# A change to a kernel

A Trainium2 kernel in raw Bass. Each change is traced through the code before it is run; then its result is given, and at the end why.

## The inputs

From the reference program:

~~~python
D_MODEL = 1024
BATCH = 1
SEQ = 256
DEPTH = 2
N_MIXERS = 2
N_SSM_LAYERS = (DEPTH + 1) // 2
N_ATTN_LAYERS = DEPTH // 2
RMS_EPS = 1e-6
SSM_GROUP = 16
SSM_GROUPS = D_MODEL // SSM_GROUP
SSM_STATE = 64
STEP_MIN = 1e-3
STEP_MAX = 1e-1
ATTN_HEAD_DIM = 64
ATTN_HEADS = D_MODEL // ATTN_HEAD_DIM
DILATED_GROUPS = ((128, 1), (512, 4), (2048, 16))
N_DIL_GROUPS = len(DILATED_GROUPS)
QKV_COLS = N_DIL_GROUPS * 3 * ATTN_HEADS * ATTN_HEAD_DIM
ATTN_BLOCK = 128
ROPE_THETA = 10000.0
PEER_HEADS = 8
PEER_N_KEYS = 128
PEER_N_EXPERTS = PEER_N_KEYS * PEER_N_KEYS
PEER_KEY_DIM = 256
PEER_HALF = PEER_KEY_DIM // 2
PEER_TOPK = 16
PEER_CHUNK = 128
kernel_name = "hybrid_s5_dilated_attn_peer"
_drawn_inputs = setup_inputs
def setup_inputs(seed: int = 0) -> dict:
    key = jax.random.key(seed)
    ks = jax.random.split(key, 20)
    f32 = jnp.float32
    nrm = jax.random.normal
    nA, nB = N_SSM_LAYERS, N_ATTN_LAYERS
    G, P, H = SSM_GROUPS, SSM_STATE, SSM_GROUP
    x = nrm(ks[0], (BATCH, SEQ, D_MODEL), f32)
    norm_mix = 1.0 + 0.02 * nrm(ks[1], (DEPTH, D_MODEL), f32)
    norm_ffn = 1.0 + 0.02 * nrm(ks[2], (DEPTH, D_MODEL), f32)
    norm_final = 1.0 + 0.02 * nrm(ks[3], (D_MODEL,), f32)
    s5_lam_re = -0.5 + 0.01 * nrm(ks[4], (nA, G, P), f32)
    s5_lam_im = jnp.pi * jnp.arange(P, dtype=f32) + 0.01 * nrm(ks[5], (nA, G, P), f32)
    s5_log_step = jax.random.uniform(ks[6], (nA, G), f32,
                                     minval=math.log(STEP_MIN), maxval=math.log(STEP_MAX))
    s5_b_re = nrm(ks[7], (nA, G, P, H), f32) * (2 * H) ** -0.5
    s5_b_im = nrm(ks[8], (nA, G, P, H), f32) * (2 * H) ** -0.5
    s5_c_re = nrm(ks[9], (nA, G, H, P), f32) * (2 * P) ** -0.5
    s5_c_im = nrm(ks[10], (nA, G, H, P), f32) * (2 * P) ** -0.5
    s5_d = nrm(ks[11], (nA, D_MODEL), f32)
    s5_w_glu = nrm(ks[12], (nA, D_MODEL, 2 * D_MODEL), f32) * D_MODEL ** -0.5
    attn_w_qkv = nrm(ks[13], (nB, D_MODEL, QKV_COLS), f32) * D_MODEL ** -0.5
    attn_w_o = nrm(ks[14], (nB, ATTN_HEADS * ATTN_HEAD_DIM, D_MODEL), f32) * (
        ATTN_HEADS * ATTN_HEAD_DIM) ** -0.5
    peer_w_q = nrm(ks[15], (DEPTH, D_MODEL, PEER_HEADS * PEER_KEY_DIM), f32) * D_MODEL ** -0.5
    peer_sub_keys = nrm(ks[16], (DEPTH, PEER_HEADS, 2, PEER_N_KEYS, PEER_HALF), f32) * PEER_HALF ** -0.5
    peer_u = nrm(ks[17], (DEPTH, PEER_N_EXPERTS, D_MODEL), f32) * D_MODEL ** -0.5
    peer_v = nrm(ks[18], (DEPTH, PEER_N_EXPERTS, D_MODEL), f32) * PEER_HEADS ** -0.5
    return {"x": x, "norm_mix": norm_mix, "norm_ffn": norm_ffn, "norm_final": norm_final,
            "s5_lam_re": s5_lam_re, "s5_lam_im": s5_lam_im, "s5_log_step": s5_log_step,
            "s5_b_re": s5_b_re, "s5_b_im": s5_b_im, "s5_c_re": s5_c_re, "s5_c_im": s5_c_im,
            "s5_d": s5_d, "s5_w_glu": s5_w_glu, "attn_w_qkv": attn_w_qkv, "attn_w_o": attn_w_o,
            "peer_w_q": peer_w_q, "peer_sub_keys": peer_sub_keys, "peer_u": peer_u,
            "peer_v": peer_v}
def setup_inputs(seed=0):
    import zlib
    import numpy as np
    out = dict(_drawn_inputs(seed))
    spreads = {}
    factors = {}
    for name, (base, spread) in spreads.items():
        noise = np.random.default_rng([zlib.crc32(name.encode()), seed]).standard_normal(out[name].shape)
        drawn = base * np.exp(spread * noise) if base else spread * noise
        out[name] = __import__('jax').numpy.asarray(drawn.astype(out[name].dtype))
    for name, factor in factors.items():
        out[name] = (out[name] * factor).astype(out[name].dtype)
    return out
~~~

## The kernel

This version passes the check below. Parts that the changes do not touch are left out, as marked.

~~~python
from contextlib import ExitStack
import numpy as np
import concourse.bass as bass
from concourse import mybir
F32 = mybir.dt.float32
U32 = mybir.dt.uint32
ALU = mybir.AluOpType
ACT = mybir.ActivationFunctionType
AX = mybir.AxisListType
P = 128
D = 1024
SEQ = 256
NC = SEQ // P
KT = D // P
EPS = 1e-6
GROUPS, STATE, GH = 64, 64, 16
PAIRS = GROUPS // 2
PPT = PAIRS // KT
HEADS, DH = 16, 64
DILATED = ((128, 1), (512, 4), (2048, 16))
NG = len(DILATED)
PH, NKEYS, TOPK = 8, 128, 16
QUARTERS = 4
QH, QHP = PH // QUARTERS, 2 * PH // QUARTERS
QSTEPS = QH * TOPK
HP = 2 * PH
STEPS = PH * TOPK
RING = 8
PAIRS_G = STEPS // 2
QUAD = 4
TG = P // QUAD
QUADS = STEPS // QUAD
QPQ = QUADS // QUARTERS
BLOCK = 512
NH = HEADS // 2
NEG = -3.0e38
MASKED = -8.0e30
TWO_PI = 6.283185
HALF_PI = 1.5707963
ROUND = 12582912.0
GLU, WQ0, ITEMS0 = 0, 4, 8
QKV, WO, WQ1, ITEMS1 = 0, 18, 20, 24
C_ID, C_RAMP, C_IOTA, C_COS, C_SIN, C_REP, C_ALL = 0, 128, 256, 272, 400, 528, 656
M_AT = (0, NG * P)
M_ALL = NG * P + NG * 2 * P
A_WORDS = 15872
def item(layer, c, i):
    return (ITEMS0 * c if layer == 0 else NC * ITEMS0 + ITEMS1 * c) + i - WQ0
def norm_event(layer, c, ffn):
    return 4 * layer + 2 * c + ffn
def build(nc, x, gains, lam, b_in, c_out, d_skip, w_glu, w_qkv, w_o, w_q, keys, experts, consts,
          masks, out):
    ctx = ExitStack()
    with ctx:
        def sb(name, shape, dt=F32):
            return ctx.enter_context(nc.sbuf_tensor(name, shape, dt))
        def sem(name):
            return ctx.enter_context(nc.semaphore(name))
        X = sb("X", [P, NC, D])
        H = sb("H", [P, D])
        Hrep = sb("Hrep", [P, QUAD, D])
        hT = sb("hT", [P, KT, P])
        gT = sb("gT", [P, KT, P])
# ... lines 64 to 67 left out
        con = sb("con", [P, C_ALL])
        sel = sb("sel", [P, 2, QSTEPS])
        lay = sb("lay", [P, NC, 2, QUAD, QUADS])
        rows = lay[:, :, 0].bitcast(U32)
        dots = sb("dots", [P, 2, 2])
        gelus = sb("gelus", [P, 2, 2])
        S = sb("S", [P, 2, 2, TG])
        zs = sb("zs", [P, 3, PAIRS])
        stat = sb("stat", [P, 8])
        half_pi = sb("half_pi", [P, 1])
        mx = sb("mx", [P, NC * HEADS])
        nmx = sb("nmx", [P, NC * HEADS])
        den = sb("den", [P, NC * HEADS])
        rden = sb("rden", [P, NC * HEADS])
        skip = sb("skip", [P, KT])
        ps = ctx.enter_context(nc.psum_tensor("ps", [P, 8, 512], F32))
# ... lines 84 to 86 left out
        rep = con[:, C_REP:C_REP + P]
        own = con[:, C_REP:C_REP + TG]
        def banks(a, b):
            return ps[:, a:b, :].rearrange("p b n -> p (b n)")
        def view(t, at, *shape):
            n = int(np.prod(shape))
            v = t[:, at:at + n]
            if len(shape) == 2:
                v = v.rearrange("p (a b) -> p a b", a=shape[0])
            if len(shape) == 3:
                v = v.rearrange("p (a b c) -> p a b c", a=shape[0], b=shape[1])
            return v
        def spread(ap, axis, shape):
            return ap.unsqueeze(axis).to_broadcast(shape)
        cosT = view(area, 0, PAIRS, P)
        sinT = view(area, 4096, PAIRS, P)
        WB = view(area, 8192, KT, 2, P)
        CW = view(area, 10240, PAIRS, 2, 32)
# ... lines 105 to 108 left out
        ZR = [view(hflat, 1024 * i, PPT, P) for i in range(2)]
        ZI = [view(hflat, 1024 * i + 512, PPT, P) for i in range(2)]
# ... lines 111 to 121 left out
        EQ = view(area, 15360, QSTEPS, TOPK)
# ... lines 123 to 131 left out
        grec = view(qs, 418, QH)
        keyj = view(qs, 420, QSTEPS)
        gex = view(qs, 452, QH, TOPK)
        K0 = view(area, 0, NG, 8, P)
# ... lines 136 to 138 left out
        QT = view(area, 9216, NG, 4, P)
        RA = view(area, 10752, BLOCK)
        RB = view(area, 11264, BLOCK)
        RR = [view(area, 11776 + BLOCK * i, BLOCK) for i in range(2)]
        SS = [view(area, 10752 + 768 * i, 768) for i in range(2)]
        PT = [view(area, 12288 + 768 * i, 768) for i in range(2)]
        mask = view(area, 13824, 2 * NG * P)
        O = view(area, 14592, D)
        ring = view(ringmem, 0, RING, 2 * D)
        x_in = [sem(f"x_in{c}") for c in range(NC)]
        con_in = sem("con_in")
        lam_in = sem("lam_in")
# ... lines 151 to 194 left out
        sel_ready = sem("sel_ready")
        idx_ready = sem("idx_ready")
        h_spread = sem("h_spread")
        hrep_ready = sem("hrep_ready")
        landed = [sem(f"landed{i}") for i in range(RING)]
        dots_ready = sem("dots_ready")
        gelu_ready = sem("gelu_ready")
        gated = sem("gated")
        s_ready = sem("s_ready")
        v_pe = sem("v_pe")
        peer_done = sem("peer_done")
        acc_roped = sem("acc_roped")
# ... lines 207 to 224 left out
        class Gather:
            def __init__(self, slot):
                self.slot, self.done = slot, 0
            def at(self, phase, n):
                if phase is None:
                    return
                end = STEPS * phase + 2 * min(n, PAIRS_G)
                while self.done < end:
                    self.slot(self.done)
                    self.done += 1
        TOPK_PARTS = 4
        S5_AT, S5_K = 14, 4
        GLU_AT, NORM1_AT, WQ_AT = 46, 51, 54
        QKV_AT = 6
        HEADS_AT = (17, 17)
        HEAD_TICKS = (2, 1)
        HALF_AT = (17, 21)
        WO_AT = (40, 49)
        @block.sync
        def _(sp):
# ... lines 245 to 273 left out
            def next_gain(e, n):
                sp.wait_ge(normed, e)
                sp.dma_start(gain[:, :], gains[n:n + 1, :].to_broadcast([P, D])).then_inc(gain_in, 16)
            def load_keys(phase, ready, count):
                sp.wait_ge(ready, count)
                sp.dma_start(keysT, keys[phase // NC]).then_inc(keys_in, 16)
            for i in range(4):
                sp.dma_start(wglu[i].rearrange("p k n -> p (k n)"), w_glu[i]).then_inc(glu_in[i], 16)
# ... lines 282 to 291 left out
            weights(0, 1, 6, 8)
            for c in range(NC):
                next_gain(4 + 2 * c, 2)
                weights(1, c, 0, 2)
                next_gain(5 + 2 * c, 3)
                weights(1, c, 2, 8)
                sp.wait_ge(idx_ready, QUARTERS * (2 + c))
                n = NG * P * (c + 1)
                sp.dma_start(mask[:, 0:n], masks[:, M_AT[c]:M_AT[c] + n]).then_inc(mask_in, 16)
# ... lines 301 to 303 left out
            next_gain(8, 4)
            for c in range(NC):
                sp.wait_ge(out_ready, c + 1)
                sp.dma_start(out[c * P:(c + 1) * P, :], H[:, :]).then_inc(out_done, 16)
            sp.wait_ge(out_done, 16 * NC)
        @block.tensor
        def _(pe):
            def slot(s):
                u, second = divmod(s, 2)
                if not second:
                    return
                phase, at = divmod(s, STEPS)
                n, j = divmod(at, QUAD)
                pe.wait_ge(s_ready, u + 1)
                if n == 0 and phase:
                    pe.wait_ge(peer_done, phase)
                for half in range(2):
                    for i in range(2):
                        t = j - 1 + i
                        last = pe.matmul(ps[TG * t:TG * (t + 1), half, :], S[:, u % 2, i, :],
                                         ring[:, (2 * u + i) % RING, D + half * 512:D + (half + 1) * 512],
                                         start=(n == 0), stop=(n == QUADS - 1), skip_group_check=True)
                last.then_inc(v_pe, 1)
            g = Gather(slot)
            def spread_h(phase, to=(2, 3)):
                pe.wait_ge(normed, norm_event(phase // NC, phase % NC, 1) + 1)
                for u in range(2 * QUAD):
                    j, half = divmod(u, 2)
                    rows_j = slice(TG * j, TG * (j + 1))
                    if u >= len(to):
                        pe.wait_ge(hrep_ready, 2 * QUAD * phase + u - len(to) + 1)
                    pe.matmul(ps[:, to[u % len(to)], :], rep[rows_j, :], H[rows_j, half * 512:(half + 1) * 512],
                              start=True, stop=True, skip_group_check=True).then_inc(h_spread, 1)
            def turn(src, event):
                pe.wait_ge(normed, event + 1)
                for k in range(KT):
                    last = pe.transpose(ps[:, 2 + k // 4, (k % 4) * P:(k % 4 + 1) * P],
                                        src[:, k * P:(k + 1) * P], ident)
                last.then_inc(turned, 1)
            def project(n, bank, act):
                pe.wait_ge(w_in[n % 2], 16 * (n // 2 + 1))
                for k in range(KT):
                    last = pe.matmul(ps[:, bank, :], act[:, k, :], wt[:, n % 2, k, :], start=(k == 0),
                                     stop=(k == KT - 1))
                last.then_inc(w_used, 1)
            def project_turned(n, bank):
                pe.wait_ge(w_in[n % 2], 16 * (n // 2 + 1))
                for k in range(KT):
                    for m in range(4):
                        last = pe.matmul(ps[:, bank, m * P:(m + 1) * P], wt[:, n % 2, k, m * P:(m + 1) * P],
                                         hT[:, k, :], start=(k == 0 and m == 0), stop=(k == KT - 1),
                                         skip_group_check=True)
                last.then_inc(w_used, 1)
            def peer_scores(gphase, layer, c, at_norm, at_wq):
                e, ph = norm_event(layer, c, 1), NC * layer + c
                g.at(gphase, at_norm + 2)
                turn(H, e)
                for i in range(QUARTERS + 1):
                    g.at(gphase, at_wq + i)
                    if i == 0:
                        pe.wait_ge(hT_ready, e + 1)
                    if i < QUARTERS:
                        project_turned(item(layer, c, (WQ0, WQ1)[layer] + i), 4 + i)
                    if i == 1:
                        pe.wait_ge(keys_in, 16 * (ph + 1))
                    if i >= 1:
                        pe.wait_ge(q_copied, QUARTERS * ph + i)
                        for m in range(QHP):
                            hp = QHP * (i - 1) + m
# ... lines 373 to 376 left out
            def s5_bu(c, k):
                u = KT * c + k
                if k >= 1:
                    pe.wait_ge(bu_used, u)
                for r in range(2):
                    for q in range(PPT):
                        quad = slice(32 * q, 32 * (q + 1))
                        last = pe.matmul(ps[:, 4 + q, r * P:(r + 1) * P], WB[quad, k, r, :],
                                         hT[quad, k, :], start=True, stop=True, skip_group_check=True)
                last.then_inc(bu_ready, 1)
# ... lines 387 to 419 left out
            def glu_rest(k):
                return pe.matmul(ps[:, 4, 0:P], gT[:, k, :], wglu[1][:, k, 384:512], start=(k == 0),
                                 stop=(k == KT - 1), skip_group_check=True)
            def first_scores():
# ... lines 424 to 426 left out
                def score(i):
                    pe.wait_ge(q_copied, i + 1)
                    for m in range(QHP):
                        last = pe.matmul(ps[:, 4 + i, m * P:(m + 1) * P], qT[:, i % 2, m, :],
                                         keysT[:, QHP * i + m, :], start=True, stop=True,
                                         skip_group_check=True)
                    last.then_inc(score_done, 1)
# ... lines 434 to 436 left out
                spread_h(0, (0, 1, 2, 3))
                for i in range(1, QUARTERS + 1):
                    if i < QUARTERS:
                        project_turned(item(0, 0, WQ0 + i), 4 + i)
                    if i >= 2:
                        score(i - 1)
            def layer0(gphase, c):
# ... lines 444 to 449 left out
                else:
                    pe.wait_ge(idx_ready, QUARTERS)
                s5_bu(c, 0)
                for k in range(KT):
# ... lines 454 to 473 left out
            def attn_turn(n):
                m = 2 * (n // 3) + n % 3
                pe.wait_ge(roped, m + 1)
                if m >= 2:
                    pe.wait_ge(qk_copied, m - 1)
                for j in range(4):
                    last = pe.transpose(ps[:, 4 + m % 2, j * P:(j + 1) * P],
                                        RR[m % 2][:, j * P:(j + 1) * P], ident)
                last.then_inc(qk_turned, 1)
# ... lines 483 to 489 left out
                        at = (1 - c) * 512 * (u % 2) + (gr * (c + 1) + kb) * P
                        kt = K0[rows, gr, 4 * half + h // 2, :] if kb == 0 else K1[rows, gr, h // 2, :]
                        last = pe.matmul(ps[:, 2 + at // 512, at % 512:at % 512 + P],
                                         QT[rows, gr, h // 2, :], kt, start=True, stop=True,
                                         skip_group_check=True)
                last.then_inc(s_done, 1)
            def attn_pt(c, half, h):
                u = HEADS * c + NH * half + h
                pe.wait_ge(p_ready, u + 1)
                if u:
                    pe.wait_ge(pT_copied, u)
                for j in range(NG * (c + 1)):
                    last = pe.transpose(ps[:, 5 + j // 4, (j % 4) * P:(j % 4 + 1) * P],
                                        SS[u % 2][:, j * P:(j + 1) * P], ident)
                last.then_inc(p_turned, 1)
            def attn_pv(c, half, h):
                u = HEADS * c + NH * half + h
                pe.wait_ge(pT_copied, u + 1)
                if h == 0 and u:
                    pe.wait_ge(o_scaled, 2 * c + half)
                n = NG * (c + 1)
                for j in range(n):
                    gr, kb = divmod(j, c + 1)
                    vv = (V0[:, gr, (NH * half + h) * DH:(NH * half + h + 1) * DH] if kb == 0 else
                          V1[:, gr, h * DH:(h + 1) * DH])
                    last = pe.matmul(ps[:, 7, h * DH:(h + 1) * DH], PT[u % 2][:, j * P:(j + 1) * P], vv,
                                     start=(j == 0), stop=(j == n - 1), skip_group_check=True)
                last.then_inc(pv_done, 1)
            def layer1(gphase, c):
                e = norm_event(1, c, 0)
                g.at(gphase, 3)
                turn(H, e)
                for half in range(2):
                    base = QKV_AT + HALF_AT[c] * half
                    for j in range(11):
                        g.at(gphase, base + j)
                        n = 9 * (2 * c + half) + j
                        if j < 9:
                            if j == 0 and half == 0:
                                pe.wait_ge(hT_ready, e + 1)
                            if j == 0 and half == 1:
                                pe.wait_ge(s_masked, HEADS * c + NH)
                            if j >= 2 and j % 3 == 1:
                                pe.wait_ge(acc_v, (n - 2) // 3 + 1)
                            elif j >= 2:
                                pe.wait_ge(acc_roped, 2 * ((n - 2) // 3) + (n - 2) % 3 + 1)
                            project(item(1, c, QKV + 9 * half + j), 2 + j % 2, hT)
                        if j == 2 and half == 0:
                            pe.wait_ge(idx_ready, QUARTERS * (c + 1) + 2)
                        if j >= 2 and (j - 2) % 3 < 2:
                            attn_turn(n - 2)
                    base = HEADS_AT[c] + HALF_AT[c] * half
                    for i in range(NH + 3):
                        g.at(gphase, base + i // HEAD_TICKS[c])
                        if i == 0:
                            pe.wait_ge(idx_ready, QUARTERS * (c + 2))
                            pe.wait_ge(qk_copied, 6 * (2 * c + half + 1))
                            pe.wait_ge(acc_roped, 6 * (2 * c + half + 1))
                            pe.wait_ge(acc_v, 3 * (2 * c + half + 1))
                        if 2 <= i < NH + 2:
                            attn_pt(c, half, i - 2)
                        if i >= 3:
                            attn_pv(c, half, i - 3)
                        if i < NH:
                            attn_s(c, half, i)
                g.at(gphase, WO_AT[c])
                pe.wait_ge(o_scaled, 2 * (c + 1))
                for k in range(KT):
                    last = pe.transpose(ps[:, 2 + k // 4, (k % 4) * P:(k % 4 + 1) * P],
                                        O[:, k * P:(k + 1) * P], ident)
                last.then_inc(o_turned, 1)
                for i in range(2):
                    g.at(gphase, WO_AT[c] + 1 + i)
                    if i == 0:
                        pe.wait_ge(oT_ready, c + 1)
                    project(item(1, c, WO + i), 4 + i, gT)
                peer_scores(gphase, 1, c, WO_AT[c] + 3, WO_AT[c] + 7)
            pe.wait_ge(con_in, 16)
            layer0(None, 0)
            layer0(0, 1)
            g.at(0, PAIRS_G)
            spread_h(1)
            layer1(1, 0)
            g.at(1, PAIRS_G)
            spread_h(2)
            layer1(2, 1)
            g.at(2, PAIRS_G)
            spread_h(3)
            g.at(3, PAIRS_G)
        @block.scalar
        def _(act):
            steps = [0]
            def link(ins):
                steps[0] += 1
                ins.then_inc(act_step, 1)
                act.wait_ge(act_step, steps[0])
            def slot(s):
                u, second = divmod(s, 2)
                if not second:
                    return
                act.wait_ge(dots_ready, u + 1)
                act.activation(gelus[:, u % 2, :], dots[:, u % 2, :],
                               ACT.Gelu_apprx_tanh).then_inc(gelu_ready, 1)
                act.wait_ge(gated, u + 1)
                act.wait_ge(gelu_ready, u + 1)
                for i in range(2):
                    last = act.activation(S[:, u % 2, i, :], S[:, u % 2, i, :], ACT.Copy,
                                          scale=gelus[:, u % 2, i:i + 1])
                last.then_inc(s_ready, 1)
            g = Gather(slot)
            def spread_h(phase, src=(2, 3)):
                if phase:
                    act.wait_ge(dots_ready, PAIRS_G * phase)
                for u in range(2 * QUAD):
                    j, half = divmod(u, 2)
                    act.wait_ge(h_spread, 2 * QUAD * phase + u + 1)
                    act.copy(Hrep[:, j, half * 512:(half + 1) * 512],
                             ps[:, src[u % len(src)], :]).then_inc(hrep_ready, 1)
            def root(e):
                act.wait_ge(var_ready, e + 1)
                act.activation(stat[:, 2:3], stat[:, 1:2], ACT.Sqrt).then_inc(root_ready, 1)
            def copy_turn(dst, src_ready, count, done):
                act.wait_ge(src_ready, count)
                act.copy(dst[:, :, :].rearrange("p k t -> p (k t)"), banks(2, 4)).then_inc(done, 1)
            def peer_scores(gphase, layer, c, at_norm, at_wq):
                e, ph = norm_event(layer, c, 1), NC * layer + c
                g.at(gphase, at_norm + 1)
                root(e)
                g.at(gphase, at_norm + 3)
                copy_turn(hT, turned, e + 1, hT_ready)
                for i in range(QUARTERS):
                    g.at(gphase, at_wq + 1 + i)
                    act.wait_ge(w_used, item(layer, c, (WQ0, WQ1)[layer] + i) + 1)
                    if i >= 2:
                        act.wait_ge(score_done, QUARTERS * ph + i - 1)
                    act.copy(qT[:, i % 2].rearrange("p k t -> p (k t)"),
                             ps[:, 4 + i, :]).then_inc(q_copied, 1)
                g.at(gphase, at_wq + 1 + TOPK_PARTS)
                gate_quarter(ph, 0)
            def gate_quarter(ph, i):
                act.wait_ge(best_ready, QUARTERS * ph + i + 1)
                act.activation(gex, gex, ACT.Exp).then_inc(gate_exp, 1)
                n = QPQ * i
                act.wait_ge(sel_ready, QUARTERS * ph + i + 1)
                for j in range(QUAD):
                    for r in range(QUAD):
                        last = act.copy(lay[TG * r:TG * (r + 1), ph % NC, :, j, n:n + QPQ],
                                        sel[TG * j:TG * (j + 1), :, QPQ * r:QPQ * (r + 1)])
                link(last)
                act.copy(rows[:, ph % NC, :, n:n + QPQ],
                         lay[:, ph % NC, 0, :, n:n + QPQ]).then_inc(idx_ready, 1)
            def other_gates(ph, apart):
                for i in range(1, QUARTERS):
                    g.at(ph, apart * (TOPK_PARTS * i - 1) + 1)
                    gate_quarter(ph, i)
            def table(k):
                q = slice(PPT * k, PPT * (k + 1))
                if k == 0:
                    act.wait_ge(tab_dve, 1)
                else:
                    act.wait_ge(tab_pool, k)
                link(act.activation(cosT[:, q, :], sinT[:, q, :], ACT.Abs))
                act.activation(cosT[:, q, :], cosT[:, q, :], ACT.Sin, bias=half_pi[:, 0:1], scale=-TWO_PI)
                act.activation(sinT[:, q, :], sinT[:, q, :], ACT.Sin, scale=TWO_PI).then_inc(tab_act, 1)
            def place_c():
                for w, scale in enumerate((1.0, -1.0)):
                    act.wait_ge(c_ready, w + 1)
                    for a in range(2):
                        half = slice(STATE * a, STATE * (a + 1))
                        act.activation(CW[half, :, w, GH * a:GH * (a + 1)], tmpc[half, w], ACT.Copy,
                                       scale=scale).then_inc(cw_ready, 1)
            def gelu_y(c, k):
                act.wait_ge(y_skip, KT * c + k + 1)
                act.activation(gT[:, k, :], gT[:, k, :], ACT.Gelu_apprx_tanh).then_inc(y_gelu, 1)
            def first_layer0():
                copy_turn(hT, turned, 1, hT_ready)
                for k in range(3):
                    table(k)
                place_c()
                for k in range(KT):
                    if k + 3 < KT:
                        table(k + 3)
                    if k + 1 < KT:
                        act.wait_ge(y_skip, k + 1)
                        act.activation(ps[:, 2, 0:P], ramp, ACT.Copy, scale=0.0)
                    gelu_y(0, k)
                for half in range(2):
                    act.wait_ge(glu_used, half + 1)
                    act.activation(sig[:, half * BLOCK:(half + 1) * BLOCK], ps[:, half, :],
                                   ACT.Sigmoid).then_inc(sig_ready, 1)
                e = norm_event(0, 0, 1)
                root(e)
                copy_turn(hT, turned, e + 1, hT_ready)
                def copy_q(i):
                    act.wait_ge(w_used, item(0, 0, WQ0 + i) + 1)
                    if i >= 2:
                        act.wait_ge(score_done, i - 1)
                    act.copy(qT[:, i % 2].rearrange("p k t -> p (k t)"), ps[:, 4 + i, :]).then_inc(q_copied, 1)
                copy_q(0)
                act.wait_ge(z0_ready, KT)
                spread_h(0, (0, 1, 2, 3))
                gate_quarter(0, 0)
                for i in range(1, QUARTERS):
                    copy_q(i)
            def layer0(gphase, c):
                e = norm_event(0, c, 0)
                root(e)
                copy_turn(hT, turned, e + 1, hT_ready)
                other_gates(0, 1)
                for k in range(KT):
                    g.at(gphase, S5_AT + S5_K * (k + 1))
                    gelu_y(c, k)
                g.at(gphase, GLU_AT + 4)
                act.wait_ge(w_used, item(0, c, GLU + 4))
                act.activation(sig, banks(6, 8), ACT.Sigmoid).then_inc(sig_ready, 1)
                peer_scores(gphase, 0, c, NORM1_AT, WQ_AT)
            def exp_p(c, half, h):
                u, n = HEADS * c + NH * half + h, NG * P * (c + 1)
                act.wait_ge(nmx_ready, u + 1)
                act.activation(SS[u % 2][:, 0:n], SS[u % 2][:, 0:n], ACT.Exp, bias=nmx[:, u:u + 1],
                               scale=DH ** -0.5, accum_out=den[:, u:u + 1]).then_inc(p_ready, 1)
            def copy_pt(c, half, h):
                u, n = HEADS * c + NH * half + h, NG * P * (c + 1)
                act.wait_ge(p_turned, u + 1)
                if u >= 2:
                    act.wait_ge(pv_done, u - 1)
                act.copy(PT[u % 2][:, 0:n], banks(5, 7)[:, 0:n]).then_inc(pT_copied, 1)
            def layer1(gphase, c):
# ... lines 718 to 723 left out
                for half in range(2):
                    base = QKV_AT + HALF_AT[c] * half
                    for j in range(9 + 3):
# ... lines 727 to 734 left out
                        if j >= 3 and (j - 3) % 3 < 2:
                            gr, k = divmod(j - 3, 3)
                            m = 6 * (2 * c + half) + 2 * gr + k
                            act.wait_ge(qk_turned, m + 1)
# ... lines 739 to 756 left out
            act.wait_ge(lam_dve, 2)
            act.activation(sn, frac, ACT.Sin, scale=TWO_PI).then_inc(lam_act, 1)
            act.wait_ge(zeroed, 3)
            link(act.activation(absf, frac, ACT.Abs))
            act.activation(cs, absf, ACT.Sin, bias=half_pi[:, 0:1], scale=-TWO_PI).then_inc(lam_act, 1)
            first_layer0()
            layer0(0, 1)
            g.at(0, PAIRS_G)
            spread_h(1)
            layer1(1, 0)
            g.at(1, PAIRS_G)
            spread_h(2)
            layer1(2, 1)
            g.at(2, PAIRS_G)
            spread_h(3)
            other_gates(3, 3)
            g.at(3, 3 * 3 * TOPK_PARTS + 4)
            root(8)
            g.at(3, PAIRS_G)
            root(9)
        @block.gpsimd
        def _(pool):
            pool.memset(WB.rearrange("p a b c -> p (a b c)"), 0.0).then_inc(zeroed, 1)
            pool.memset(CW.rearrange("p a b c -> p (a b c)"), 0.0).then_inc(zeroed, 1)
            pool.memset(half_pi[:, :], HALF_PI).then_inc(zeroed, 1)
            steps = [0]
            def link(ins):
                steps[0] += 1
                ins.then_inc(pool_step, 1)
                pool.wait_ge(pool_step, steps[0])
            def table(k):
                q, shape = slice(PPT * k, PPT * (k + 1)), [P, PPT, P]
                link(pool.tensor_tensor(sinT[:, q, :], spread(ramp, 1, shape), spread(frac[:, q], 2, shape),
                                        ALU.mult))
                link(pool.tensor_scalar(cosT[:, q, :], sinT[:, q, :], ROUND, -ROUND, ALU.add, ALU.add))
                pool.tensor_tensor(sinT[:, q, :], sinT[:, q, :], cosT[:, q, :],
                                   ALU.subtract).then_inc(tab_pool, 1)
            def c_planes():
                pool.wait_ge(craw_in, 16)
                pool.wait_ge(coef_ready, 1)
                shape = [P, PAIRS, GH]
                re, im = spread(cre, 2, shape), spread(cim, 2, shape)
                pool.tensor_tensor(tmpc[:, 0], craw[:, 0], re, ALU.mult)
                link(pool.tensor_tensor(tmpc[:, 1], craw[:, 1], im, ALU.mult))
                pool.tensor_tensor(tmpc[:, 0], tmpc[:, 0], tmpc[:, 1], ALU.subtract).then_inc(c_ready, 1)
                pool.wait_ge(c_ready, 1)
                pool.tensor_tensor(tmpc[:, 1], craw[:, 0], im, ALU.mult)
                link(pool.tensor_tensor(craw[:, 1], craw[:, 1], re, ALU.mult))
                pool.tensor_tensor(tmpc[:, 1], tmpc[:, 1], craw[:, 1], ALU.add).then_inc(c_ready, 1)
            def products(k):
                q = slice(PPT * k, PPT * (k + 1))
                if k:
                    pool.wait_ge(y_ready, k)
                    pool.wait_ge(z0_ready, k)
                pool.wait_ge(zr_ready, k + 1)
                pool.tensor_tensor(Q1, cosT[:, q, :], ZR[k % 2], ALU.mult)
                pool.tensor_tensor(Q2, sinT[:, q, :], ZR[k % 2], ALU.mult).then_inc(pool_prod, 1)
            def last_state(k):
                q, end = slice(PPT * k, PPT * (k + 1)), slice(P - 1, P)
                pool.wait_ge(pool_prod, k + 1)
                pool.wait_ge(prod_ready, k + 1)
                pool.tensor_tensor(z0re[:, q].unsqueeze(2), Q1[:, :, end], Q3[:, :, end], ALU.add)
                pool.tensor_tensor(z0im[:, q].unsqueeze(2), Q2[:, :, end], Q4[:, :, end],
                                   ALU.add).then_inc(z0_ready, 1)
            pool.wait_ge(con_in, 16)
            pool.wait_ge(lam_dve, 2)
            table(1)
            table(2)
            c_planes()
            for k in range(KT):
                products(k)
                last_state(k)
                if k + 3 < KT:
                    table(k + 3)
            for s in range(2 * NC * STEPS):
                phase, at = divmod(s, STEPS)
                n, j = divmod(at, QUAD)
                if at % QSTEPS == 0:
                    pool.wait_ge(idx_ready, QUARTERS * phase + at // QSTEPS + 1)
                if s >= RING:
                    pool.wait_ge(v_pe, (s - RING) // 2 + 1)
                pool.indirect_dma_start(
                    ring[:, s % RING, :], None, experts[phase // NC],
                    bass.IndirectOffsetOnAxis(ap=rows[:, phase % NC, j, n:n + 1], axis=0)
                ).then_inc(landed[s % RING], 16)
        @block.vector
        def _(v):
            steps = [0]
            def link(ins):
                steps[0] += 1
                ins.then_inc(dve, 1)
                v.wait_ge(dve, steps[0])
            def slot(s):
                u, second = divmod(s, 2)
                phase, at = divmod(s, STEPS)
                n, j = divmod(at, QUAD)
                c, b, i = phase % NC, u % 2, s % RING
                if not second:
                    if at % QSTEPS == 0:
                        v.wait_ge(idx_ready, QUARTERS * phase + at // QSTEPS + 1)
                    if u >= 2:
                        v.wait_ge(v_pe, u - 1)
                    shape = [P, 2, TG]
                    v.tensor_tensor(S[:, b], spread(own, 1, shape),
                                    spread(lay[:, c, 1, j:j + 2, n], 2, shape), ALU.mult).then_inc(gated, 1)
                if n == 0:
                    v.wait_ge(hrep_ready, 2 * QUAD * phase + 2 * j + 2)
                v.wait_ge(landed[i], 16 * (s // RING + 1))
                last = v.tensor_tensor_reduce(ring[:, i, 0:D], ring[:, i, 0:D], Hrep[:, j, :],
                                              1.0, 0.0, ALU.mult, ALU.add, dots[:, b, second:second + 1])
                if not second:
                    return
                last.then_inc(dots_ready, 1)
            g = Gather(slot)
            def peer_end(phase):
                c = phase % NC
                g.at(phase, PAIRS_G)
                v.wait_ge(v_pe, PAIRS_G * (phase + 1))
                v.tensor_tensor(X[:, c, :], X[:, c, :], banks(0, 2), ALU.add).then_inc(peer_done, 1)
            def norm(gphase, start, c, e, done, h_free, count, between=None):
                link(v.tensor_tensor_reduce(gflat, X[:, c, :], X[:, c, :], 1.0, 0.0, ALU.mult,
                                            ALU.add, stat[:, 0:1]))
                v.tensor_scalar(stat[:, 1:2], stat[:, 0:1], 1.0 / D, EPS, ALU.mult,
                                ALU.add).then_inc(var_ready, 1)
                if between:
                    between()
                g.at(gphase, start + 1)
                v.wait_ge(root_ready, e + 1)
                link(v.reciprocal(stat[:, 3:4], stat[:, 2:3]))
                v.wait_ge(gain_in, 16 * (min(e, 8) + 1))
                if count:
                    v.wait_ge(h_free, count)
                v.scalar_tensor_tensor(out=H[:, :], in0=X[:, c, :], scalar=stat[:, 3:4],
                                       in1=gain[:, :], op0=ALU.mult, op1=ALU.mult).then_inc(done, 1)
            def s5_lambda():
                v.wait_ge(lam_in, 16)
                v.wait_ge(lam_act, 1)
                v.tensor_tensor(xr, lre, step, ALU.mult).then_inc(lam_dve, 1)
                link(v.tensor_tensor(turn, lim, step, ALU.mult))
                link(v.tensor_scalar(turn, turn, 1.0 / (2.0 * np.pi), None, ALU.mult))
                link(v.tensor_scalar(whole, turn, ROUND, -ROUND, ALU.add, ALU.add))
                v.tensor_tensor(frac, turn, whole, ALU.subtract).then_inc(lam_dve, 1)
                v.wait_ge(lam_dve, 2)
            def s5_tables():
                v.wait_ge(con_in, 16)
                for k in range(1):
                    q = slice(PPT * k, PPT * (k + 1))
                    shape = [P, PPT, P]
                    link(v.tensor_tensor(sinT[:, q, :], spread(ramp, 1, shape),
                                         spread(frac[:, q], 2, shape), ALU.mult))
                    link(v.tensor_scalar(cosT[:, q, :], sinT[:, q, :], ROUND, -ROUND, ALU.add, ALU.add))
                    v.tensor_tensor(sinT[:, q, :], sinT[:, q, :], cosT[:, q, :],
                                    ALU.subtract).then_inc(tab_dve, 1)
            def s5_coef():
                v.wait_ge(lam_act, 4)
                v.tensor_tensor(lbim, mag, sn, ALU.mult)
                v.tensor_tensor(ta, lre, lre, ALU.mult)
                v.tensor_tensor(tb, lim, lim, ALU.mult)
                link(v.tensor_tensor(lbre, mag, cs, ALU.mult))
                v.tensor_tensor(dn, ta, tb, ALU.add)
                link(v.tensor_scalar(lbre, lbre, -1.0, None, ALU.add))
                v.reciprocal(rdn, dn)
                v.tensor_tensor(ta, lbre, lre, ALU.mult)
                link(v.tensor_tensor(tb, lbim, lim, ALU.mult))
                link(v.tensor_tensor(cre, ta, tb, ALU.add))
                v.tensor_tensor(cre, cre, rdn, ALU.mult)
                v.tensor_tensor(ta, lbim, lre, ALU.mult)
                link(v.tensor_tensor(tb, lbre, lim, ALU.mult))
                link(v.tensor_tensor(cim, ta, tb, ALU.subtract))
                v.tensor_tensor(cim, cim, rdn, ALU.mult).then_inc(coef_ready, 1)
            def tile_of(t, k):
                return t[:, PPT * k:PPT * (k + 1), :]
            def s5_rotate(c, k):
                u = KT * c + k
                if u:
                    v.wait_ge(prod_ready, u)
                v.wait_ge(bu_ready, u + 1)
                v.wait_ge(tab_act, k + 1)
                co, si = tile_of(cosT, k), tile_of(sinT, k)
                bre, bim = ps[:, 4:8, 0:P], ps[:, 4:8, P:2 * P]
                v.tensor_tensor(T1, co, bre, ALU.mult)
                v.tensor_tensor(T2, si, bim, ALU.mult)
                link(v.tensor_tensor(T3, si, bre, ALU.mult))
                link(v.tensor_tensor(T1, T1, T2, ALU.add))
                v.tensor_tensor(T2, co, bim, ALU.mult).then_inc(bu_used, 1)
                v.wait_ge(bu_used, u + 1)
                link(v.tensor_tensor(T2, T2, T3, ALU.subtract))
            def s5_scan(c, k):
                u = KT * c + k
                zr, zi = T3, T1
                for src, dst, z0 in ((T1, zr, z0re), (T2, zi, z0im)):
                    for q in range(PPT):
                        n = PPT * k + q
                        last = v.tensor_tensor_scan(dst[:, q, :], mag[:, n:n + 1].to_broadcast([P, P]),
                                                    src[:, q, :], z0[:, n:n + 1], ALU.mult, ALU.add)
                    link(last)
                co, si = tile_of(cosT, k), tile_of(sinT, k)
                v.wait_ge(y_ready, u)
                v.tensor_tensor(P1, co, zr, ALU.mult)
                v.tensor_tensor(P2, si, zr, ALU.mult)
                v.scalar_tensor_tensor(out=P3, in0=si, scalar=-1.0, in1=zi, op0=ALU.mult, op1=ALU.mult)
                v.tensor_tensor(P4, co, zi, ALU.mult).then_inc(prod_ready, 1)
            def first_rotate(k):
                v.wait_ge(bu_ready, k + 1)
                v.wait_ge(tab_act, k + 1)
# ... lines 962 to 990 left out
            def s5_skip(c, k):
                if c == 0 and k == 0:
                    v.wait_ge(skip_in, 16)
                v.wait_ge(y_ready, KT * c + k + 1)
                v.scalar_tensor_tensor(out=gT[:, k, :], in0=hT[:, k, :], scalar=skip[:, k:k + 1],
                                       in1=ps[:, 2, 0:P], op0=ALU.mult,
                                       op1=ALU.add).then_inc(y_skip, 1)
# ... lines 998 to 1038 left out
            def top_k(gphase, start, ph, i):
                for part in range(TOPK_PARTS):
                    g.at(gphase, start + part)
                    top_k_part(ph, i, part)
            def top_k_part(ph, i, part):
                c = ph % NC
                (best_of_halves, sum_pairs, best_of_sums, find_experts)[part](ph, c, i)
            def best_of_halves(ph, c, i):
                sc = ps[:, 4 + i, :].rearrange("p (a n) -> p a n", a=QHP)
                v.wait_ge(score_done, QUARTERS * ph + i + 1)
                for m in range(QHP):
                    last = v.max(stop[:, m, 0:8], sc[:, m, :])
                link(last)
                for m in range(QHP):
                    v.match_replace(S2[:, m, :], stop[:, m, 0:8], sc[:, m, :], NEG)
                    last = v.max_index(itop[:, m, 0:8], stop[:, m, 0:8], sc[:, m, :])
                link(last)
            def sum_pairs(ph, c, i):
# ... lines 1057 to 1065 left out
                link(v.tensor_tensor(cand.rearrange("p h (i j) -> p h i j", j=TOPK),
                                     spread(halves[:, :, 0, :], 3, shape),
                                     spread(halves[:, :, 1, :], 2, shape), ALU.add))
            def best_of_sums(ph, c, i):
                cand2 = S2.rearrange("p (h two) n -> p h (two n)", two=2)
# ... lines 1071 to 1085 left out
            def find_experts(ph, c, i):
# ... lines 1087 to 1092 left out
                for src, half, found in ((posjf, 1, keyj), (posif, 0, flat)):
                    shape = [P, QSTEPS, TOPK]
                    link(v.tensor_tensor(EQ, spread(src.rearrange("p h k -> p (h k)"), 2, shape),
                                         spread(iota, 1, shape), ALU.is_equal))
                    eq4 = EQ.rearrange("p (h k) i -> p h k i", h=QH)
                    link(v.tensor_tensor(eq4, eq4, spread(ihalves[:, :, half, :], 2,
                                                          [P, QH, TOPK, TOPK]), ALU.mult))
                    link(v.tensor_reduce(found, EQ, AX.X, ALU.add))
                if QUARTERS * ph + i:
                    v.wait_ge(idx_ready, QUARTERS * ph + i)
                v.scalar_tensor_tensor(out=sel[:, 0, :], in0=flat, scalar=float(NKEYS),
                                       in1=keyj, op0=ALU.mult, op1=ALU.add)
                v.wait_ge(gate_exp, QUARTERS * ph + i + 1)
                link(v.tensor_reduce(gsum, gex, AX.X, ALU.add))
                link(v.reciprocal(grec, gsum))
                v.tensor_tensor(sel[:, 1, :].rearrange("p (h k) -> p h k", h=QH), gex,
                                spread(grec, 2, [P, QH, TOPK]), ALU.mult).then_inc(sel_ready, 1)
            def other_quarters(ph, apart):
                for i in range(1, QUARTERS):
                    for part in range(TOPK_PARTS):
                        g.at(ph, apart * (TOPK_PARTS * (i - 1) + part) + 1)
                        top_k_part(ph, i, part)
            def rope(c, half, j):
# ... lines 1116 to 1123 left out
                if m:
                    v.wait_ge(roped, m)
                v.tensor_tensor(ra, acc, spread(cos, 1, shape), ALU.mult)
                v.tensor_tensor(rb, acc, spread(sin, 1, shape), ALU.mult).then_inc(acc_roped, 1)
                v.wait_ge(acc_roped, m + 1)
                if m >= 2:
# ... lines 1130 to 1133 left out
            def attn_mask(c, half, h):
                u, n = HEADS * c + NH * half + h, NG * P * (c + 1)
                v.wait_ge(s_done, u + 1)
                if u >= 2:
                    v.wait_ge(p_turned, u - 1)
                at = (1 - c) * 512 * (u % 2)
                v.tensor_tensor_reduce(SS[u % 2][:, 0:n], banks(2, 4)[:, at:at + n], mask[:, 0:n],
                                       1.0, NEG, ALU.add, ALU.max, mx[:, u:u + 1]).then_inc(s_masked, 1)
                v.wait_ge(s_masked, u + 1)
                v.tensor_scalar(nmx[:, u:u + 1], mx[:, u:u + 1], -(DH ** -0.5), None,
                                ALU.mult).then_inc(nmx_ready, 1)
            def attn_scale(c, half):
                u = HEADS * c + NH * half
                v.wait_ge(pv_done, u + NH)
                v.wait_ge(p_ready, u + NH)
                link(v.reciprocal(rden[:, u:u + NH], den[:, u:u + NH]))
                v.tensor_tensor(O[:, half * BLOCK:(half + 1) * BLOCK].rearrange("p (h e) -> p h e", h=NH),
                                ps[:, 7, :].rearrange("p (h e) -> p h e", h=NH),
                                spread(rden[:, u:u + NH], 2, [P, NH, DH]), ALU.mult).then_inc(o_scaled, 1)
            def layer1(gphase, c):
                norm(gphase, 0, c, norm_event(1, c, 0), normed, h_spread, 2 * QUAD * (2 + c))
                for half in range(2):
                    base = QKV_AT + HALF_AT[c] * half
                    for n in range(1 if half == 0 else base + 1, base + 10):
                        g.at(gphase, n)
                        if half == 0 and n <= (QUARTERS - 1) * TOPK_PARTS:
                            i, part = divmod(n - 1, TOPK_PARTS)
                            top_k_part(gphase, i + 1, part)
                        j = n - base - 1
# ... lines 1163 to 1182 left out
            v.wait_ge(x_in[1], 16)
            norm(None, 0, 1, norm_event(0, 1, 0), normed, h_spread, 2 * QUAD)
            other_quarters(0, 1)
            layer0(0, 1)
# ... lines 1187 to 1194 left out
            other_quarters(3, 3)
            norm(3, 3 * 3 * TOPK_PARTS + 4, 0, 8, out_ready, h_spread, 2 * QUAD * 4)
            peer_end(3)
            v.wait_ge(peer_done, 4)
            norm(None, 0, 1, 9, out_ready, out_done, 16)
def _constants():
# ... lines 1201 to 1204 left out
    con[:, C_REP:C_REP + P] = np.tile(np.eye(TG), (QUAD, QUAD))
    inv = np.float32(10000.0) ** (-np.arange(DH // 2, dtype=np.float32) / np.float32(DH // 2))
    ang = np.arange(SEQ, dtype=np.float32)[:, None] * inv.astype(np.float32)[None, :]
    for c in range(NC):
        a = np.tile(ang[c * P:(c + 1) * P], (1, 2))
        con[:, C_COS + DH * c:C_COS + DH * (c + 1)] = np.cos(a)
        con[:, C_SIN + DH * c:C_SIN + DH * (c + 1)] = np.sin(a)
    masks = np.zeros((P, M_ALL), np.float32)
    for c in range(NC):
        n = P * (c + 1)
        for g, (window, dilation) in enumerate(DILATED):
# ... lines 1216 to 1221 left out
    def by_state(t):
        return t.reshape(PAIRS, 2, STATE).transpose(1, 2, 0).reshape(P, PAIRS)
# ... lines 1224 to 1227 left out
    def by_item(w):
        n = w.shape[1] // BLOCK
        return w.reshape(KT, P, n, BLOCK).transpose(2, 1, 0, 3).reshape(n, P, KT * BLOCK)
# ... lines 1231 to 1247 left out
def kernel(**inputs):
# ... lines 1249 to 1253 left out
    ap = {k: nc.dram_tensor(k, a.shape, mybir.dt.from_np(a.dtype), kind="ExternalInput").ap()
          for k, a in arrays.items()}
    out = nc.dram_tensor("out", (SEQ, D), F32, kind="ExternalOutput").ap()
# ... lines 1257 to 1261 left out
~~~

## The check

Each version is built for the chip and then run in the instruction-level simulator with its race detector on. The run must end, and the outputs must be finite and agree with the reference within bounds. A version can fail by a data race, a semaphore race, a deadlock, NaN or inf, wrong values, a read of memory that it has not written, or a refusal by the build. The simulator fills memory that was never written with NaN and refuses most reads of bytes that still belong to an earlier tile.

## Change 1, to the kernel above

~~~diff
--- before.py
+++ after.py
@@ -587,6 +587,16 @@
                 u, second = divmod(s, 2)
                 if not second:
                     return
+                phase, at = divmod(s, STEPS)
+                n, j = divmod(at, QUAD)
+                if at % QSTEPS == 1:
+                    act.wait_ge(idx_ready, QUARTERS * phase + at // QSTEPS + 1)
+                if u >= 2:
+                    act.wait_ge(v_pe, u - 1)
+                for i in range(2):
+                    last = act.activation(S[:, u % 2, i, :], own, ACT.Copy,
+                                          scale=lay[:, phase % NC, 1, j - 1 + i, n:n + 1])
+                last.then_inc(gated, 1)
                 act.wait_ge(dots_ready, u + 1)
                 act.activation(gelus[:, u % 2, :], dots[:, u % 2, :],
                                ACT.Gelu_apprx_tanh).then_inc(gelu_ready, 1)
@@ -854,11 +864,6 @@
                 if not second:
                     if at % QSTEPS == 0:
                         v.wait_ge(idx_ready, QUARTERS * phase + at // QSTEPS + 1)
-                    if u >= 2:
-                        v.wait_ge(v_pe, u - 1)
-                    shape = [P, 2, TG]
-                    v.tensor_tensor(S[:, b], spread(own, 1, shape),
-                                    spread(lay[:, c, 1, j:j + 2, n], 2, shape), ALU.mult).then_inc(gated, 1)
                 if n == 0:
                     v.wait_ge(hrep_ready, 2 * QUAD * phase + 2 * j + 2)
                 v.wait_ge(landed[i], 16 * (s // RING + 1))
~~~

### Trace

1. The diff has two hunks.
   - Hunk 1 (scalar `slot`): for odd `s` it adds a wait on `idx_ready` when `at % QSTEPS == 1`, a wait on `v_pe` for `u >= 2`, and two Copy activations from `own` into `S[:, u % 2, i, :]`. Their scales come from `lay[:, phase % NC, 1, j - 1 + i, n:n + 1]`, and the second increments `gated`.
   - Hunk 2 (vector `slot`): it removes the wait on `v_pe` and the product into `S[:, b]` that incremented `gated`. The `idx_ready` wait, the `landed` wait and the reduction into `dots` stay.

2. Are the new ACT operands legal and correctly indexed? `S[:, b, i, :]` and `own` are both [128, 32] in SBUF. The scale is a [128, 1] pointer operand, a form the Trainium skill allows for ACTIVATE.
   - For s=1: phase 0, at 1, n=0, j=1, so columns 0 and 1 are read.
   - For s=3: j=3, so columns 2 and 3 are read.
   - For s=511: phase 3, at 127, n=31, j=3.
   
   The removed product used `j:j + 2` with j even, which gives the same columns. Shapes and values agree.

3. Who writes `own` and `lay` before the new reads? `own` is a slice of `con`. ACT's first `table` waits for `tab_dve`, incremented by vector code after `v.wait_ge(con_in, 16)`, so con has landed. `lay` is written by ACT itself in `gate_quarter`; the last plane copy is linked, and the row copy behind it increments `idx_ready`. At s=1 the threshold is 1, at s=33 it is 2, at s=129 it is 5. Each covers the quarter about to be read.

4. Can ACT now wait on something it must itself issue later?
   - `idx_ready`: in the old version `dots_ready` at `u + 1` already implied the vector's `idx_ready` wait, so ACT's position relative to `gate_quarter` had to satisfy the same threshold.
   - `v_pe`: at u=2, ACT needs `v_pe` 1. PE's pair 0 needs `s_ready` 1, issued two ACT pairs earlier.
   - Across a phase: at u=66 ACT needs `v_pe` 65. PE's pair 64 needs `peer_done` 1, which vector issues in `peer_end(0)` after `v_pe` 64. That requires only pairs up to 63.
   
   No cycle appears.

5. Are `S` and `gated` still sound? PE reads `S[u % 2]` for pair u-2 and then increments `v_pe` to u-1. ACT waits for u-1 before overwriting. ACT is a strict FIFO, the second Copy carries `gated`, and `act.wait_ge(gated, u + 1)` precedes the in-place scaling. `gated` now has one incrementer, ACT, as it had one before. This hand-over is closed by those waits.

6. What else did the removed `v.wait_ge(v_pe, u - 1)` order? It stood ahead of the vector's write
   `dots[:, b, second:second + 1]`, with `b = u % 2`. ACT reads the same half in `act.activation(gelus[:, u % 2, :], dots[:, u % 2, :], ...)`. The old chain was: gelu of u-2, then `s_ready` u-1, then PE pair u-2, then `v_pe` u-1, then the vector's write for pair u. The question is whether another wait replaces it.

7. Candidate: the `landed` wait. Pool issues gather s after `pool.wait_ge(v_pe, (s - RING) // 2 + 1)` when `s >= RING`.
   - At s=4 (u=2) there is no such wait, since 4 < 8.
   - At s=8 (u=4) the threshold is 1, so only pair 0 is finished; the reader that matters is pair 2.
   - At s=100 (u=50) the threshold is 47, so pairs through 46 are finished; the reader is pair 48.
   - At s=510 (u=255) the threshold is 252, so pairs through 251 are finished; the reader is pair 253.
   
   The ring is four pairs deep while `dots` is two deep. `landed` falls two pairs short every time.

8. Candidate: the remaining vector waits in `slot`. `hrep_ready` applies only at n=0, the first two pairs of a phase. `idx_ready` applies every 32 slots, that is, every 16 pairs. For u=2 (s=4: n=1, j=0) neither applies.

   Outside `slot`, `other_quarters(0, 1)` calls `g.at(0, 1)`, `g.at(0, 2)`, `g.at(0, 3)`, with one top-k part after each. Pair 2 is therefore issued after `best_of_halves` and `sum_pairs`. The first waits on `score_done`, a PE increment that does not follow gelu of pair 0; the second is partly left out, as are `best_of_sums` and `find_experts`, so this earliest site is not settled wholly by printed lines.

9. A site with no unseen line between pairs: `peer_end(3)` calls `g.at(phase, PAIRS_G)`, which runs the remaining pairs consecutively. For u=250 (s=500: at 116, n=29, j=0) the vector waits only for `landed[4]` at 16*63=1008. That implies `v_pe` 247, so gelu of pair 246 is done. The vector's writes at s=500 and s=501 to `dots[:, 0]` have no ordering after ACT's read of `dots[:, 0]` for u=248.

10. Does the `dots_ready` semaphore protect the reader? It orders a write before its own read. ACT's `act.wait_ge(dots_ready, u + 1)` also passes when the vector is further ahead, so nothing holds the vector back. ACT is also likelier to lag now: before each gelu it waits for `v_pe` and runs two extra Copies. If the vector overtakes, pair u-2's gelu takes pair u's dots.

11. Other users of the removed wait: the ring reduction is closed by `landed`, `gelus` is written and read by ACT alone and its overwrite is closed by ACT's own new wait on `v_pe` at u - 1, and `Hrep` rewriting still waits on `dots_ready` at `PAIRS_G * phase`. Only `dots` loses its ordering.

12. Weighing: operands, indices, `S`, `lay` and `gated` hold, and no deadlock was found. The write of `dots[:, u % 2]` against ACT's read two pairs earlier is left unordered, on every stretch where slots run without an intervening ACT-dependent wait. Wrong values would need the vector actually to overtake, whereas the missing order is there whatever the timing. The forecast is that the race detector reports a data race on `dots`.

Verdict before the run: it fails with a data race (chance of passing: 4 in 100).

### Result

The version failed with a data race.

~~~text
RaceCondition: Single-core race (core 0)
WRITE(dots) without proper synchronization with prior op READ(dots) which is Activation instruction #89, but this WRITE is only synchronized with Activation instructions through #85.
Prior Instruction I-4082 : ACT Activation wait:S[dots_ready]>=1 out=[dt.float32@gelus_set:[[4, 128], [1, 2]]] in=[dt.float32@dots_set:[[4, 128], [1, 2]], 0, 1, 0] func=ActivationFunctionType.Gelu_apprx_tanh  update:S[gelu_ready]++1
Current Instruction I-9655 : DVE TENSOR_TENSOR_REDUCE wait:S[landed4]>=16 out=[dt.float32@ringmem_set+8192:[[16384, 128], [1, 1024]], dt.float32@dots_set:[[4, 128], [1, 1]]] in=[dt.float32@ringmem_set+8192:[[16384, 128], [1, 1024]], dt.float32@Hrep_set:[[4096, 128], [1, 1024]], 0, 1] isa_opcode=174 verify=True op_name=TENSOR_TENSOR_REDUCE rd1_en=True subdim=0 shape=CustomDveShape.TTSS imm2=0.0 row=1 perf_max=0 stateful=False 
~~~

## Trying a fix

Step 6 of the trace found this. `dots_ready` >= 1 marks the gelu of pair 0; `landed4` >= 16 marks slot 4, the first write of pair 2. The removed `v.wait_ge(v_pe, u - 1)` must return to the vector; the gate product stays on ACT.

~~~diff
--- before.py
+++ after.py
@@ -865,4 +865,6 @@
                     if at % QSTEPS == 0:
                         v.wait_ge(idx_ready, QUARTERS * phase + at // QSTEPS + 1)
+                    if u >= 2:
+                        v.wait_ge(v_pe, u - 1)
                 if n == 0:
                     v.wait_ge(hrep_ready, 2 * QUAD * phase + 2 * j + 2)
~~~

With `v_pe` at u - 1, PE has finished pair u - 2, whose `s_ready` followed ACT's gelu, so the write of `dots` is ordered. The wait stood there in the passing kernel, so any further order that rested on it returns. ACT's own waits were already implied by `dots_ready`, so no new cycle is expected. The remaining risk is a second fault in ACT's copies into `S`, hidden by the early stop. Chance of passing: 91 in 100.

The patched version passed the check.

The run confirms that this wait closes the race, and the check finds no second fault in the patched version (which was not run on a chip). It adds more order than needed: "must return to the vector" is too strong, since `gelu_ready` at u - 1, raised by the read itself, would order the same write. The patch gives up overlap between the vector's work on pair u and PE's matmuls of pair u - 2. The gate product stays on ACT.

## Why change 1 failed

The deciding rule is from the Trainium skill's overview: engines run in parallel, and unsynced concurrent access to the same memory is a real hazard. Before the change, the vector's `v_pe` wait for the product into `S` protected the `dots` half as well. On a chip (not run) DVE could overwrite dot products before gelu reads them, giving finite wrong values, so harm is possible there too.

The trace in hindsight. The forecast was right, and by the real cause. Step 6 decided it, and steps 7 and 8 showed that the remaining waits in `slot` do not replace the removed one.

Recounting gives the printed values: thresholds 1, 47 and 252 at s=8, 100 and 510; s=500 gives `landed[4]` at 1008 and `v_pe` 247.

Step 8 left the earliest site open because `sum_pairs` is partly left out, and the message settles that the race is reported there. Step 10's remark that ACT is likelier to lag is a timing guess that the result does not test. Step 9's later site is not named by the message; the restored wait covers it too. The patched version's pass bears out steps 2 to 5: the operands, `S`, `gated` and the absence of a cycle hold with the product on ACT.

To carry over. When a wait is moved with the block it seemed to serve, list every later read or write on that engine that relied on it, and compare each double buffer's depth (here two pairs in `dots`) with the distance that the remaining waits cover (four pairs in `ring`).
